# A change to a kernel

A Trainium2 kernel in raw Bass. Each change is traced through the code before it is run; then its result is given, and at the end why.

## The inputs

From the reference program:

~~~python
D_MODEL = 1024
BATCH = 1
SEQ = 256
DEPTH = 2
GRID_W = 64
CTX_LEN = 256
N_MOD = 6
EPS = 1e-6
D_CONV = D_MODEL // 2
CONV_WIDTH = 31
D_POOL = D_MODEL // 2
POOL_WINDOWS = (2, 4, 8, 16)
POOL_GROUP = D_POOL // len(POOL_WINDOWS)
EVEN_IN = 2 * D_CONV + D_POOL
EVEN_MIX = D_CONV + D_POOL
MLA_HEADS = 4
Q_LORA = D_MODEL // 4
KV_LORA = D_MODEL // 8
QK_NOPE = 128
QK_ROPE = 64
V_HEAD = 128
DIFF_HEADS = 4
DIFF_QK = 64
DIFF_V = 128
DIFF_QK_COLS = DIFF_HEADS * 2 * DIFF_QK
Q_COLS = Q_LORA + DIFF_QK_COLS
KV_COLS = KV_LORA + QK_ROPE + DIFF_QK_COLS + DIFF_HEADS * DIFF_V
ODD_IN = Q_COLS + KV_COLS
ODD_MIX = MLA_HEADS * V_HEAD + DIFF_HEADS * DIFF_V
MLA_SCALE = (QK_NOPE + QK_ROPE) ** -0.5
DIFF_SCALE = DIFF_QK ** -0.5
ROPE_BASE = 10000.0
Q_BLOCK = 128
N_EXPERTS = 32
N_GROUPS = 8
EXPERTS_PER_GROUP = N_EXPERTS // N_GROUPS
TOP_K = 2
D_EXPERT = 256
N_EVEN = (DEPTH + 1) // 2
N_ODD = DEPTH // 2
kernel_name = "hybrid_conv_pool_mla_diffattn_moe_dit"
~~~

The reference program's inputs, by name, type and shape:

~~~text
x: float32 [1, 256, 1024]
c: float32 [1, 1024]
ctx: float32 [1, 256, 1024]
c_ctx: float32 [1024]
mod_w: float32 [2, 1024, 6144]
mod_b: float32 [2, 6144]
norm_g: float32 [2, 2, 1024]
even_w_in: float32 [1, 1024, 1536]
conv_dw_w: float32 [1, 31, 512]
conv_dw_b: float32 [1, 512]
conv_ln_g: float32 [1, 512]
conv_ln_b: float32 [1, 512]
pool_w: float32 [1, 4, 128, 128]
pool_scale: float32 [1, 512]
even_w_out: float32 [1, 1024, 1024]
odd_w_in: float32 [1, 1024, 1984]
mla_g_cq: float32 [1, 256]
mla_w_uq: float32 [1, 256, 768]
mla_g_ckv: float32 [1, 128]
mla_w_ukv: float32 [1, 128, 1024]
qk_g_mla: float32 [1, 2, 192]
qk_g_diff: float32 [1, 2, 64]
diff_lambda: float32 [1, 4, 64]
diff_sub_g: float32 [1, 128]
odd_w_out: float32 [1, 1024, 1024]
router_w: float32 [1024, 32]
router_b: float32 [32]
moe_w_gate: float32 [2, 32, 1024, 256]
moe_w_up: float32 [2, 32, 1024, 256]
moe_w_down: float32 [2, 32, 256, 1024]
~~~

## The kernel

This version passes the check below. Parts that the changes do not touch are left out, as marked.

~~~python
from contextlib import ExitStack
import math
import numpy as np
import concourse.bass as bass
from concourse import mybir
P = 128
D = 1024
KC = D // P
NT = 4
HALF = 256
TOK = 512
N_MOD = 6
EPS = 1e-6
TAPS = 31
PADC = TAPS // 2
PADP = 8
WINDOWS = (2, 4, 8, 16)
GROUPS = 8
EPG = 4
EXPERTS = 32
DE = 256
ST = 64
RING = 6
LAM_INIT = 0.8 - 0.6 * math.exp(-0.3)
MLA_SCALE = (128 + 64) ** -0.5
DIFF_SCALE = 64 ** -0.5
ALU = mybir.AluOpType
ACT = mybir.ActivationFunctionType
AX = mybir.AxisListType
F32 = mybir.dt.float32
U32 = mybir.dt.uint32
I32 = mybir.dt.int32
def moe_plan(layer):
    tokens = TOK if layer == 0 else HALF
    c = 2 if layer == 0 else 1
    over = (tokens - c * ST) // ST
    return tokens // P, c, over, GROUPS * c + over
CONST = {}
# ... lines 39 to 44 left out
NCONST = _at
def constants():
    a = np.zeros((P, NCONST), np.float32)
    def put(name, v):
        lo, hi = CONST[name]
        a[:, lo:hi] = v
# ... lines 51 to 73 left out
R_MODB, R_NORM = 0, 96
R_TAPS = 128
R_CCTX, R_C, R_DWB, R_LNG, R_LNB, R_PSC, R_GCQ, R_GCKV, R_SUBG, R_QN, R_KN = (
    256, 264, 272, 276, 280, 284, 288, 290, 291, 292, 293)
NROWS3 = 38
B_RB, B_QKM, B_QKD, B_LAM = 0, 32, 416, 544
NB = 800
# ... lines 81 to 98 left out
OIN = [(960, 1472), (1472, 1984), (768, 960), (0, 256), (256, 768)]
def generator_kernel(nc, a, out):
    STREAM, MOE_AT = stream_plan()
    where = {u: n for n, u in enumerate(STREAM)}
    with ExitStack() as ctx:
        def sb(name, shape, dt=F32):
            return ctx.enter_context(nc.sbuf_tensor(name, shape, dt))
        sems = {}
        def sem(name):
            if name not in sems:
                sems[name] = ctx.enter_context(nc.semaphore(name))
            return sems[name]
# ... lines 111 to 119 left out
        X = sb("X", [P, NT, D])
        ring = sb("ring", [P, RING, 4096])
        hT = sb("hT", [P, KC, TOK])
        B = sb("B", [P, 4096])
        GB = sb("GB", [P, 2, D])
        MR = sb("MR", [P, 2, 512])
        rows = MR[:, 0, 0:384].rearrange("p (b d) -> p b d", b=3)
        WORK = sb("WORK", [P, 8704])
        small = sb("small", [P, 860])
        smalli = sb("smalli", [P, 40], U32)
        bank = [ctx.enter_context(nc.psum_tensor(f"bank{i}", [P, 512], F32)) for i in range(8)]
        h2d = nc.dram_tensor("h2_rows", (TOK, D), F32, kind="Internal").ap()
        yd = nc.dram_tensor("y_rows", (22 * ST, D), F32, kind="Internal").ap()
        def C(name, lo=0, hi=None):
            s, e = CONST[name]
            return cst[:, s + lo:(e if hi is None else s + hi)]
        ident = C("ident")
        used = [0]
        def cut(n):
            used[0] += n
            return small[:, used[0] - n:used[0]]
        ss = cut(4)
        rstd = cut(4)
        XS = B[:, :].rearrange("p (i d) -> p i d", i=NT)
        mixT = B[:, :].rearrange("p (m t) -> p m t", m=8)
        def slot(n, w=512):
            return ring[:, n % RING, 0:8 * w].rearrange("p (k n) -> p k n", k=8)
        def loaded(eng, n):
            eng.wait_ge(sem(f"weights_in{n % RING}"), 32 * (n // RING + 1))
        def passed(eng):
            eng.sem_inc(sem("passed"), 1)
        def load_sources(u):
# ... lines 152 to 179 left out
        def expert_sources(L, e, n, what):
            if what == "gu":
                s = slot(n)
                return [(s[:, :, 256 * i:256 * i + 256],
                         a[name][L, e].rearrange("(k p) n -> p k n", p=P)) for i, name in enumerate(("moe_w_gate", "moe_w_up"))]
            d = ring[:, n % RING, :].rearrange("p (x f n) -> p x f n", x=2, f=2)
            return [(d[:, i], a["moe_w_down"][L, e + i].rearrange("(f p) n -> p f n", p=P)) for i in (0, 1)]
        def routing(L):
            nt, c, over, ntile = moe_plan(L)
            base = used[0]
            r = {}
            for name, w in (("score", nt * 32), ("biased", nt * 32), ("hl", nt * 16 * 2), ("m12", nt * 8 * 3), ("gs", nt * 8),
                            ("gm", nt), ("G", nt * 8), ("sel4", nt * 8), ("w4", nt * 8), ("wsum", nt), ("winv", nt),
                            ("sc1", nt * 8), ("rank", nt), ("q", nt), ("m", nt), ("tile", nt), ("isov", nt), ("tmp", nt * 2), ("ov", 8),
                            ("excl", 8), ("posf", nt), ("gov", 8)):
                r[name] = cut(w)
            used[0] = base
            return r
        ITEMS = ([("kd", t, 0) for t in range(4)] + [("vd", t, 0) for t in range(4)] + [("ckv", t, 0) for t in range(4)]
                 + [("ql", t, 0) for t in (2, 3)] + [("qd", t, 0) for t in (2, 3)]
                 + [("qm", t, p) for t in (2, 3) for p in (0, 1)] + [("kvm", t, p) for t in range(4) for p in (0, 1)])
        UNITS = [(d, h, t) for d in (0, 1) for h in range(4) for t in range(2)]
# ... lines 202 to 206 left out
        XG = [wk[0:ST, 2112 + 1024 * i:3136 + 1024 * i] for i in (0, 1)]
        HG = [wk[:, 4160 + 512 * i:4672 + 512 * i].rearrange("p (k s) -> p k s", k=KC) for i in (0, 1)]
        SG = [wk[:, 5184 + 256 * i:5440 + 256 * i] for i in (0, 1)]
        T1 = [wk[:, 5696 + 256 * i:5952 + 256 * i] for i in (0, 1)]
        HE = [wk[:, 6208 + 256 * i:6464 + 256 * i] for i in (0, 1)]
        HET = [wk[:, 6720 + 256 * i:6976 + 256 * i].rearrange("p (f s) -> p f s", f=2) for i in (0, 1)]
        YO = [wk[:, 7232 + 512 * i:7744 + 512 * i] for i in (0, 1)]
        YP = wk[:, 0:2288].rearrange("p (m s t) -> p m s t", m=4, s=2)
        PP = wk[:, 2288:2288 + 2176].rearrange("p (g s t) -> p g s t", g=4, s=2)
        CV = wk[:, 4464:4464 + 2048].rearrange("p (m t) -> p m t", m=4)
        ACC = [wk[:, 6512 + 512 * i:7024 + 512 * i] for i in (0, 1)]
        SGL = [wk[:, 7536 + 512 * i:8048 + 512 * i] for i in (0, 1)]
        TA = GB[:, 0, 0:544].rearrange("p (s t) -> p s t", s=2)
        TB = GB[:, 1, 0:544].rearrange("p (s t) -> p s t", s=2)
        LNS = hT[:, 0:4, :]
# ... lines 222 to 224 left out
        class Chain:
            def __init__(self, eng, name):
                self.eng, self.s, self.n = eng, sem(name), 0
            def __call__(self, ins):
                self.n += 1
                ins.then_inc(self.s, 1)
                self.eng.wait_ge(self.s, self.n)
        block = ctx.enter_context(nc.Block())
        MOD_ORDER = [u for u in STREAM if u[0] == "mod"]
        def freed(n):
            u = STREAM[n]
            if u[0] == "mod":
                return "mod_mm", MOD_ORDER.index(u) + 1
            if u[0] == "win":
                return ("value_mm", 2 * u[1] + 2) if u[1] < 2 else ("pool_mm", 4)
            if u[0] == "wout":
                return "out_mm", 8 * u[1] + (u[2] + 1) * (4, 2)[u[1]]
            if u[0] == "oin":
                return "proj_mm", 1 + max(i for i, it in enumerate(ITEMS) if it[0] == ("kd", "vd", "ckv", "ql", "qd")[u[1]])
            if u[0] == "lora":
                return "proj_mm", len(ITEMS)
            c = moe_plan(u[1])[1]
            if u[0] == "gu":
                return f"gu_done_{c - 1}", 16 * u[1] + u[2] // 2 + 1
            return f"down_done_{c - 1}", 16 * u[1] + u[2] + 1
        QN = [wk[:, 512 * i:512 * i + 512] for i in (0, 1)]
        SQ = [wk[:, 1024 + 512 * i:1536 + 512 * i] for i in (0, 1)]
        KR = wk[:, 2048:2304].rearrange("p (t d) -> p t d", t=4)
# ... lines 253 to 258 left out
        PT = [wk[:, 6912 + 512 * i:7424 + 512 * i] for i in (0, 1)]
        RA = wk[:, 6912:7424]
        OR = [wk[:, 7936 + 128 * i:8064 + 128 * i] for i in (0, 1)]
        RT = [wk[:, 8192 + 128 * i:8320 + 128 * i] for i in (0, 1)]
        kTn = hT[:, 0:4, :]
        VM = hT[:, 4:8, :]
        kdT = B[:, 0:2048].rearrange("p (h t) -> p h t", h=4)
        oT = B[:, 2048:4096].rearrange("p (c t) -> p c t", c=8)
        VD = X[:, 0:2, :].rearrange("p a (b d) -> p (a b) d", b=2)
        EX = GB[:, :, :].rearrange("p a (b d) -> p a b d", b=2)
# ... lines 269 to 280 left out
        OUTT = [wk[:, 6512 + 512 * i:7024 + 512 * i] for i in (0, 1)]
        def count(i, kinds):
            return sum(it[0] in kinds for it in ITEMS[:i])
        NORMED = ("kd", "ckv", "ql", "qd", "qm", "kvm")
        BLOCKS = {"kd": 4, "qd": 4, "ckv": 1, "ql": 2, "qm": 3, "kvm": 3}
# ... lines 286 to 360 left out
            def probs(i):
                pe.wait_ge(sem("probs_ready"), i + 1)
                if i:
                    pe.wait_ge(sem("pt_done"), i)
                for c in range(4):
                    mm = pe.transpose(bank[4][:, c * P:(c + 1) * P], EX[:, i % 2, 0, c * P:(c + 1) * P], ident)
                mm.then_inc(sem("probs_turned"), 1)
            def values(i):
                d, h, t = UNITS[i]
                pe.wait_ge(sem("pt_done"), i + 1)
                if i:
                    pe.wait_ge(sem("o_rows"), i)
                v = VD if d else VM
                for c in range(4):
                    mm = pe.matmul(bank[5][:, 0:P], PT[i % 2][:, c * P:(c + 1) * P], v[:, c, h * P:(h + 1) * P], start=c == 0, stop=c == 3)
                mm.then_inc(sem("pv_mm"), 1)
            def turn_o(i):
                pe.wait_ge(sem("o_rows"), i + 1)
                if i:
                    pe.wait_ge(sem("o_cols"), i)
                pe.transpose(bank[6][:, 0:P], OR[i % 2], ident).then_inc(sem("o_turned"), 1)
# ... lines 382 to 389 left out
        def attention_scalar(act):
# ... lines 391 to 442 left out
            def exps(i):
                d = UNITS[i][0]
                act.wait_ge(sem("max_done"), i + 1)
                if i >= 2:
                    act.wait_ge(sem("probs_turned"), i - 1)
                for m in range(1 + d):
                    ins = act.activation(EX[:, i % 2, m, :], bank[2 * (i % 2) + m][:, :], ACT.Exp, bias=nb[:, 2 * (i % 2) + m:2 * (i % 2) + m + 1],
                                         scale=(MLA_SCALE, DIFF_SCALE)[d], accum_out=es[:, 2 * (i % 2) + m:2 * (i % 2) + m + 1])
                ins.then_inc(sem("exp_done"), 1)
            def o_cols(i):
                d, h, t = UNITS[i]
                act.wait_ge(sem("o_turned"), i + 1)
                scale = subs[:, 0:1] if d else 1.0
                act.activation(oT[:, 4 * d + h, t * P:(t + 1) * P], bank[6][:, 0:P], ACT.Identity, scale=scale).then_inc(sem("o_cols"), 1)
            for i in range(n_units + 2):
# ... lines 458 to 461 left out
                if 0 <= i - 1 < n_units:
                    act.wait_ge(sem("probs_turned"), i)
                    if i - 1 >= 2:
                        act.wait_ge(sem("pv_mm"), i - 2)
                    act.activation(PT[(i - 1) % 2], bank[4][:, :], ACT.Copy).then_inc(sem("pt_done"), 1)
                    if UNITS[i - 1][0]:
                        j = (i - 1) % 2
# ... lines 469 to 472 left out
        def moe_scalar(act, L, gate_rows, experts):
            nt, c, over, ntile = moe_plan(L)
            act.wait_ge(sem("logits"), L + 1)
            act.activation(routing(L)["score"], bank[2][:, 0:nt * 32], ACT.Sigmoid).then_inc(sem("scored"), 1)
            for i in range(2 * nt):
                act.wait_ge(sem("h2_turned"), 8 * L + i + 1)
                act.activation(B[:, 512 * i:512 * i + 512], bank[3 + i % 2][:, :], ACT.Copy).then_inc(sem("h2_rows"), 1)
            gate_rows(f"m{L}", (0, 1) if L == 0 else (1,))
            experts(L)
            overflow_scalar(act, L)
        def overflow_count(eng, L):
            eng.wait_ge(sem("slots_ready"), L + 1)
            return eng.value_load(smalli[0:1, 33:34], min_val=0, max_val=moe_plan(L)[2])
        gu_over = hT[:, :, :]
        dn_over = B[:, :].rearrange("p (x f n) -> p x f n", x=2, f=2)
        def overflow_scalar(act, L):
            n = overflow_count(act, L)
            with act.If(n > 0):
                act.sem_inc(sem(f"over_rows{L}"), 1)
                with act.Fori(0, n) as j:
                    for q in range(2):
                        act.wait_ge(sem(f"over_gu{L}"), 4 * j + 2 * q + 3)
                        act.activation(SG[0], bank[1][:, 0:DE], ACT.Sigmoid).then_inc(sem(f"over_sg{L}"), 1)
                        act.wait_ge(sem(f"over_he_turned{L}"), 2 * j + q + 1)
                        act.activation(HET[0].rearrange("p f s -> p (f s)"), bank[3][:, 0:DE], ACT.Copy).then_inc(sem(f"over_het{L}"), 1)
                    act.wait_ge(sem(f"over_down{L}"), 2 * j + 3)
                    act.activation(YO[0], bank[5][:, :], ACT.Copy).then_inc(sem(f"over_rows{L}"), 1)
            with act.Else():
                act.nop()
            act.nop()
# ... lines 503 to 556 left out
        def overflow_pool(pool, L):
            c = moe_plan(L)[1]
            n = overflow_count(pool, L)
            with pool.If(n > 0):
                with pool.Fori(0, n) as j:
                    pool.tensor_copy(smalli[0:ST, 34:35], smalli[0:ST, bass.ds(j + (4 + 8 * c), 1)]).then_inc(sem(f"over_index{L}"), 1)
                    pool.wait_ge(sem(f"over_index{L}"), j + 1)
                    passed(pool)
# ... lines 565 to 588 left out
        def nth(tag):
            return ("a0", "m0", "a1", "m1").index(tag)
        def gates_before(tag):
            return {"a0": 0, "m0": 4, "a1": 8, "m1": 10}[tag]
        def x_tiles(tag):
            return (2, 3) if tag == "m1" else (0, 1, 2, 3)
        def norm_of(tag):
            return int(tag[1]), int(tag[0] == "m"), 3 * int(tag[0] == "m")
        def stream_cols(tag):
            return [(1, 0, 256)] if tag == "m1" else [(0, 0, 256), (1, 256, 512)]
        @block.sync
        def _(sp):
            def load(n, pairs):
                if n >= RING:
                    s, v = freed(n - RING)
                    sp.wait_ge(sem(s), v)
                for dst, src in pairs:
                    sp.dma_start(dst, src).then_inc(sem(f"weights_in{n % RING}"), 16)
            for n, u in enumerate(STREAM):
                if u[0] not in ("gu", "down"):
                    load(n, load_sources(u))
                elif n < MOE_AT[u[1]] + RING:
                    load(n, expert_sources(u[1], u[2] * (2 if u[0] == "down" else 1), n, u[0]))
                elif n == MOE_AT[u[1]] + RING:
                    L = u[1]
                    _, c, _, _ = moe_plan(L)
                    m0 = MOE_AT[L]
                    with sp.Fori(1, GROUPS) as g:
                        for j in range(RING):
                            q, kind = j // 3, ("gu", "gu", "down")[j % 3]
                            done = "down_done" if kind == "down" else "gu_done"
                            sp.wait_ge(sem(f"{done}_{c - 1}"), 16 * L + 2 * g + (q - 1))
                            e = g * EPG + 2 * q + (j % 3 if kind == "gu" else 0)
                            for dst, src in expert_sources(L, e, m0 + j, kind):
                                sp.dma_start(dst, src).then_inc(sem(f"weights_in{(m0 + j) % RING}"), 16)
        @block.tensor
        def _(pe):
# ... lines 626 to 632 left out
            def mod(u):
                i = nmod[0]
                nmod[0] += 1
                n = where[u]
                w = slot(n)
                loaded(pe, n)
                for k in range(KC):
                    mm = pe.matmul(bank[6][32 * (k % 4):32 * (k % 4) + 32, :], cs[:, k, :], w[:, k, :],
                                   start=k < 4, stop=k >= 4)
                mm.then_inc(sem("mod_mm"), 1)
                pe.wait_ge(sem("mod_rows"), i + 1)
                if i:
                    pe.wait_ge(sem("mod_cols"), i)
                for c in range(4):
                    mm = pe.matmul(bank[7][:, 2 * c:2 * c + 2], MR[:, i % 2, c * P:(c + 1) * P], C("sel"), start=True, stop=True)
                mm.then_inc(sem("mod_turned"), 1)
            def turn_x(tag, tiles):
                w = len(tiles)
                pe.wait_ge(sem("xs"), 4 * nth(tag) + w)
                for k in range(KC):
                    if k >= 2:
                        pe.wait_ge(sem(f"ht_{k % 2}"), 4 * nth(tag) + k // 2)
                    for j, t in enumerate(tiles):
                        mm = pe.transpose(bank[k % 2][:, j * P:(j + 1) * P], XS[:, t, k * P:(k + 1) * P], ident)
                    mm.then_inc(sem("turned"), 1)
            def gates(tag, L, v, streams):
                n = 0
                for s in streams:
                    for h in range(2):
                        if n >= 2:
                            pe.wait_ge(sem("gate_rows"), gates_before(tag) + n - 1)
                        for c in range(4):
                            mm = pe.matmul(bank[4 + n % 2][:, c * P:(c + 1) * P],
                                           mods[:, L, v, 4 * h + c, s:s + 1].to_broadcast([P, P]), ident, start=True, stop=True)
                        mm.then_inc(sem("gate_mms"), 1)
                        n += 1
            def project_out(L, lhs, tiles):
                for h in range(2):
                    n = where[("wout", L, h)]
                    w = slot(n)
                    loaded(pe, n)
                    for j, t in enumerate(tiles):
                        i = h * len(tiles) + j
                        if i >= 2:
                            pe.wait_ge(sem("out_used"), 8 * L + i - 1)
                        for k in range(KC):
                            mm = pe.matmul(bank[i % 2][:, :], lhs(k, j), w[:, k, :], start=k == 0, stop=k == KC - 1)
                        mm.then_inc(sem("out_mm"), 1)
            def route(L):
# ... lines 682 to 699 left out
                G = routing(L)["G"]
# ... lines 701 to 708 left out
                for t in range(nt):
                    mm = pe.matmul(bank[6][:, 0:5 * ntile], onehot[:, t * P:(t + 1) * P],
                                   brhs[:, t * 5 * ntile:(t + 1) * 5 * ntile], start=t == 0, stop=t == nt - 1)
                mm.then_inc(sem("slots"), 1)
                pe.wait_ge(sem("h2_rows"), 8 * L + 2 * nt)
            def experts(L):
                nt, c, over, ntile = moe_plan(L)
                m0 = MOE_AT[L]
                pe.wait_ge(sem("slots_ready"), L + 1)
                with pe.Fori(0, GROUPS) as g:
                    for s in range(c):
                        pe.wait_ge(sem(f"gathered_{s}"), 128 * L + 16 * g + 16)
                        if s:
                            pe.wait_ge(sem(f"hg_{s - 1}"), 8 * L + g + 1)
                        passed(pe)
                        for k in range(KC):
                            mm = pe.transpose(bank[0][:, k * ST:(k + 1) * ST], XG[s][:, k * P:(k + 1) * P], ident[0:ST, 0:ST])
                        mm.then_inc(sem(f"hg_turned_{s}"), 1)
                    for q in range(2):
                        for s in range(c):
                            if q == 0:
                                pe.wait_ge(sem(f"hg_{s}"), 8 * L + g + 1)
                            if s == 0:
                                for x in range(2):
                                    n = m0 + 3 * q + x
                                    pe.wait_ge(sem(f"weights_in{n % RING}"), 32 * g + 32 * (n // RING + 1))
                            pe.wait_ge(sem(f"he_{s}"), 16 * L + 2 * g + q + 1)
                            for k in range(KC):
                                for x in range(2):
                                    mm = pe.matmul(bank[1 + s][ST * x:ST * x + ST, :], HG[s][:, k, :],
                                                   slot(m0 + 3 * q + x)[:, k, :], start=k == 0, stop=k == KC - 1)
                            mm.then_inc(sem(f"gu_done_{s}"), 1)
                        n = m0 + 3 * q + 2
                        pe.wait_ge(sem(f"weights_in{n % RING}"), 32 * g + 32 * (n // RING + 1))
                        dn = ring[:, n % RING, :].rearrange("p (x f n) -> p x f n", x=2, f=2)
                        for s in range(c):
                            pe.wait_ge(sem(f"he_{s}"), 16 * L + 2 * g + q + 2)
                            for f in range(2):
                                mm = pe.transpose(bank[3 + s][:, f * P:(f + 1) * P], HE[s][:, f * P:(f + 1) * P], ident)
                            mm.then_inc(sem(f"he_turned_{s}"), 1)
                        for s in range(c):
                            pe.wait_ge(sem(f"het_{s}"), 16 * L + 2 * g + q + 1)
                            if q == 0:
                                pe.wait_ge(sem(f"y_rows_{s}"), 8 * L + g + 1)
                            for f in range(2):
                                for x in range(2):
                                    for h in range(2):
                                        mm = pe.matmul(bank[5 + s][ST * h:ST * h + ST, :], HET[s][:, f, ST * x:ST * x + ST],
                                                       dn[:, x, f, 512 * h:512 * h + 512],
                                                       start=q == 0 and f == 0 and x == 0, stop=q == 1 and f == 1 and x == 1)
                            mm.then_inc(sem(f"down_done_{s}"), 1)
            for v in (0, 1):
                for h in (0, 1):
                    mod(("mod", 0, v, h))
            turn_x("a0", range(4))
# ... lines 764 to 837 left out
        def _(act):
# ... lines 839 to 852 left out
            def square_rows(tag):
                if tag == "a0":
                    act.wait_ge(sem("x_in"), 64)
                else:
                    act.wait_ge(sem(f"x_done_{tag}"), 1)
                for t in x_tiles(tag):
                    if tag == "a1" and t:
                        act.wait_ge(sem("x_done_a1"), t + 1)
                    act.activation(hT[:, 2 * t:2 * t + 2, :].rearrange("p k t -> p (k t)"), X[:, t, :], ACT.Square,
                                   accum_out=ss[:, t:t + 1]).then_inc(sem("ss"), 1)
            def mod_rows(i):
                act.wait_ge(sem("mod_mm"), i + 1)
                act.activation(MR[:, i % 2, :], bank[6][:, :], ACT.Copy).then_inc(sem("mod_rows"), 1)
                _, L, v, h = MOD_ORDER[i]
                act.wait_ge(sem("mod_turned"), i + 1)
                for c in range(4):
                    r = R_MODB + 48 * L + 8 * v + 4 * h + c
                    ins = act.activation(mods[:, L, v, 4 * h + c, :], bank[7][:, 2 * c:2 * c + 2], ACT.Identity, bias=par[:, r:r + 1])
                ins.then_inc(sem("mod_cols"), 1)
            def hcols(tag):
                L, n, v = norm_of(tag)
                act.wait_ge(sem("gsc"), 2 * L + n + 1)
                for k in range(0, KC, 2):
                    act.wait_ge(sem("turned"), 8 * nth(tag) + k + 1)
                    for s, lo, hi in stream_cols(tag):
                        ins = act.activation(hT[:, k, lo:hi], bank[0][:, lo:hi], ACT.Identity,
                                             bias=mods[:, L, v, k, s:s + 1], scale=gsc[:, L, n, k, s:s + 1])
                    ins.then_inc(sem("ht_0"), 1)
            def gate_rows(tag, streams):
                n = 0
                for s in streams:
                    for h in range(2):
                        act.wait_ge(sem("gate_mms"), gates_before(tag) + n + 1)
                        act.activation(GB[:, s, 512 * h:512 * h + 512], bank[4 + n % 2][:, :], ACT.Copy)\
                           .then_inc(sem("gate_rows"), 1)
                        n += 1
            def experts(L):
                nt, c, over, ntile = moe_plan(L)
                with act.Fori(0, GROUPS) as g:
                    for q in range(2):
                        for s in range(c):
                            act.wait_ge(sem(f"gu_done_{s}"), 16 * L + 2 * g + q + 1)
                            act.activation(SG[s], bank[1 + s][:, 0:DE], ACT.Sigmoid).then_inc(sem(f"sg_{s}"), 1)
                        for s in range(c):
                            act.wait_ge(sem(f"he_turned_{s}"), 16 * L + 2 * g + q + 1)
                            act.activation(HET[s].rearrange("p f s -> p (f s)"), bank[3 + s][:, 0:DE], ACT.Copy)\
                               .then_inc(sem(f"het_{s}"), 1)
                    for s in range(c):
                        act.wait_ge(sem(f"down_done_{s}"), 16 * L + 2 * g + 2)
                        act.wait_ge(sem(f"y_free_{s}"), 8 * L + g + 1)
                        act.activation(YO[s], bank[5 + s][:, :], ACT.Copy).then_inc(sem(f"y_rows_{s}"), 1)
            square_rows("a0")
            for i in range(4):
                mod_rows(i)
            hcols("a0")
# ... lines 908 to 943 left out
        def attention_vector(dve, link):
# ... lines 945 to 949 left out
            red(lam[:, 0:2], lamp.rearrange("p (a d) -> p a d", a=2), AX.X, ALU.add).then_inc(sem("lam_dots"), 1)
            ts(subs[:, 0:1], par[:, R_SUBG:R_SUBG + 1], 1.0 - LAM_INIT, None, ALU.mult).then_inc(sem("sub_scale"), 1)
            def rope(rows_, n, t, out_):
                r4 = rows_.rearrange("p (n a d) -> p n a d", n=n, a=2)
# ... lines 954 to 964 left out
            for i, (kind, t, p) in enumerate(ITEMS):
# ... lines 966 to 990 left out
                if kind == "kvm":
                    two = src[:, :].rearrange("p (h d) -> p h d", h=2)[:, :, 0:P]
                    tt(qn[:, 0:256].rearrange("p (h d) -> p h d", h=2), two, rb_, ALU.mult).then_inc(sem("item_dve"), 1)
                    tt(rt.rearrange("p (h d) -> p h d", h=2), KR[:, t, :].unsqueeze(1).to_broadcast([P, 2, 64]),
                       r.unsqueeze(2).to_broadcast([P, 2, 64]), ALU.mult).then_inc(sem("rows_done"), 1)
# ... lines 996 to 1018 left out
            for i in range(n_units + 1):
                if i < n_units:
# ... lines 1021 to 1025 left out
                    link(ins)
                    ts(nb[:, o:o + 1 + d], mx[:, o:o + 1 + d], -(MLA_SCALE, DIFF_SCALE)[d], None, ALU.mult).then_inc(sem("max_done"), 1)
                if i:
                    j = i - 1
# ... lines 1030 to 1047 left out
                    if j >= 2:
                        dve.wait_ge(sem("o_turned"), j - 1)
                    ts(OR[j % 2], bank[5][:, 0:P], scale, None, ALU.mult).then_inc(sem("o_rows"), 1)
        @block.vector
        def _(dve):
# ... lines 1053 to 1067 left out
            def norm_scale(L, n):
                dve.wait_ge(sem("mod_cols"), 12 * L + (4 if n == 0 else 10))
                g = par[:, R_NORM + 16 * L + 8 * n:R_NORM + 16 * L + 8 * n + 8]
                for s in range(2):
                    ins = dve.scalar_tensor_tensor(out=gsc[:, L, n, :, s], in0=mods[:, L, 3 * n + 1, :, s], scalar=1.0, in1=g, op0=ALU.add, op1=ALU.mult)
                ins.then_inc(sem("gsc"), 1)
            def norm_rows(tag):
                L, n, v = norm_of(tag)
                dve.wait_ge(sem("rstd"), nth(tag) + 1)
                for t in x_tiles(tag):
                    ts(XS[:, t, :], X[:, t, :], rstd[:, t:t + 1], None, ALU.mult).then_inc(sem("xs"), 1)
                dve.wait_ge(sem("gsc"), 2 * L + n + 1)
                for k in range(1, KC, 2):
                    dve.wait_ge(sem("turned"), 8 * nth(tag) + k + 1)
                    for s, lo, hi in stream_cols(tag):
                        ins = ts(hT[:, k, lo:hi], bank[1][:, lo:hi], gsc[:, L, n, k, s:s + 1], mods[:, L, v, k, s:s + 1], ALU.mult, ALU.add)
                    ins.then_inc(sem("ht_1"), 1)
            def add_out(L, streams):
                nj = 2 * len(streams)
                dve.wait_ge(sem("gate_rows"), gates_before(f"a{L}") + 2 * len(streams))
                for h in range(2):
                    for j in range(nj):
                        i = h * nj + j
                        dve.wait_ge(sem("out_mm"), 8 * L + i + 1)
                        if i >= 2:
                            dve.wait_ge(sem("x_added"), 8 * L + i - 1)
                        tt(OUTT[i % 2], bank[i % 2][:, :], GB[:, streams[j // 2], 512 * h:512 * h + 512], ALU.mult).then_inc(sem("out_used"), 1)
            def route(L):
# ... lines 1096 to 1117 left out
                G = r["G"]
# ... lines 1119 to 1161 left out
                ex, gid = r["tmp"][:, 0:nt], r["tmp"][:, nt:2 * nt]
                link(dve.scalar_tensor_tensor(out=ex, in0=gid, scalar=-float(c), in1=ex, op0=ALU.mult, op1=ALU.add))
                link(dve.scalar_tensor_tensor(out=ex, in0=ex, scalar=7.0 * c, in1=r["isov"], op0=ALU.add, op1=ALU.mult))
                link(dve.scalar_tensor_tensor(out=r["tile"], in0=gid, scalar=float(c), in1=r["q"], op0=ALU.mult, op1=ALU.add))
                link(tt(r["tile"], r["tile"], ex, ALU.add))
                link(dve.scalar_tensor_tensor(out=r["posf"], in0=r["tile"], scalar=float(ST), in1=r["m"], op0=ALU.mult, op1=ALU.add))
                dve.tensor_copy(smalli[:, 0:nt], r["posf"])
                for t in range(nt):
                    ts(onehot[:, t * P:(t + 1) * P], C("iota64"), r["m"][:, t:t + 1], None, ALU.is_equal)
                    o = t * 5 * ntile
                    ts(brhs[:, o:o + ntile], C("iota", 0, ntile), r["tile"][:, t:t + 1], C("tok", t, t + 1), ALU.is_equal, ALU.mult)
                    for e in range(4):
                        ins = ts(brhs[:, o + (e + 1) * ntile:o + (e + 2) * ntile], C("iota", 0, ntile), r["tile"][:, t:t + 1],
                                 w4[:, 4 * t + e:4 * t + e + 1], ALU.is_equal, ALU.mult)
                ins.then_inc(sem("onehot"), 1)
                link(tt(r["excl"], r["excl"], r["ov"], ALU.add))
                link(tt(big[:, 0:8 * over].rearrange("p (j g) -> p j g", g=8), r["excl"].unsqueeze(1).to_broadcast([P, over, 8]),
                        C("iota", 0, over).unsqueeze(2).to_broadcast([P, over, 8]), ALU.is_le))
                link(red(r["gov"][:, 0:over], big[:, 0:8 * over].rearrange("p (j g) -> p j g", g=8), AX.X, ALU.add))
                ts(smalli[:, 26:26 + over], r["gov"][:, 0:over], float(GROUPS - 1), None, ALU.min)
                dve.tensor_copy(smalli[:, 33:34], r["excl"][:, 7:8])
                dve.wait_ge(sem("slots"), L + 1)
                for x in range(2):
                    dve.tensor_copy(cwt[ST * x:ST * x + ST, 0:2 * ntile].rearrange("p (n q) -> p q n", q=2),
                                    bank[6][ST * x:ST * x + ST, ntile:5 * ntile].rearrange("p (q x n) -> p x q n", q=2, x=2)[:, x])
                dve.tensor_copy(smalli[:, 4:4 + ntile], bank[6][:, 0:ntile]).then_inc(sem("slots_ready"), 1)
            def experts(L):
                nt, c, over, ntile = moe_plan(L)
                dve.wait_ge(sem("slots_ready"), L + 1)
                with dve.Fori(0, GROUPS) as g:
                    for s in range(c):
                        dve.wait_ge(sem(f"hg_turned_{s}"), 8 * L + g + 1)
                        dve.tensor_copy(HG[s].rearrange("p k s -> p (k s)"), bank[0][:, :]).then_inc(sem(f"hg_{s}"), 1)
                    for q in range(2):
                        for s in range(c):
                            dve.wait_ge(sem(f"sg_{s}"), 16 * L + 2 * g + q + 1)
                            dve.scalar_tensor_tensor(out=T1[s], in0=SG[s], scalar=cwt[:, bass.ds(2 * c * g + (2 * s + q), 1)],
                                                     in1=bank[1 + s][:, 0:DE], op0=ALU.mult, op1=ALU.mult).then_inc(sem(f"t1_{s}"), 1)
                            dve.wait_ge(sem(f"t1_{s}"), 16 * L + 2 * g + q + 1)
                            dve.tensor_tensor(HE[s], T1[s], bank[1 + s][:, DE:2 * DE], ALU.mult).then_inc(sem(f"he_{s}"), 1)
            def add_moe(L):
                nt = moe_plan(L)[0]
                dve.wait_ge(sem("gate_rows"), gates_before(f"m{L}") + (4, 2)[L])
                for j in range(nt):
                    t = j if L == 0 else 2 + j
                    yg = B[:, j * D:(j + 1) * D]
                    dve.wait_ge(sem("y_gathered"), 64 * L + 16 * nt)
                    link(tt(yg, yg, GB[:, t // 2, :], ALU.mult))
                    tt(X[:, t, :], X[:, t, :], yg, ALU.add).then_inc(sem("x_done_a1" if L == 0 else "x_done_end"), 1)
# ... lines 1211 to 1240 left out
            for t in range(NT):
                ts(LNS[:, t, :], bank[t][:, :], mv[:, 2 * t:2 * t + 1], lrs[:, t:t + 1], ALU.subtract, ALU.mult).then_inc(sem("ln_rows"), 1)
            for m in range(4):
                dve.wait_ge(sem("ln_sig"), m + 1)
# ... lines 1245 to 1263 left out
        def _(pool):
# ... lines 1265 to 1277 left out
            def power(dst, src, n, scale, name):
                link(pool.tensor_scalar(dst, src, scale, EPS, ALU.mult, ALU.add))
                pool.tensor_tensor(dst, dst, C("half", 0, 1).to_broadcast([P, n]), ALU.pow).then_inc(sem(name), 1)
            def rstd_of(tag):
                t = x_tiles(tag)
                pool.wait_ge(sem("ss"), 4 * nth(tag) + len(t))
                power(rstd[:, t[0]:], ss[:, t[0]:], len(t), 1.0 / D, "rstd")
            def add_out(L, tiles):
                for h in range(2):
                    for j, t in enumerate(tiles):
                        i = h * len(tiles) + j
                        pool.wait_ge(sem("out_used"), 8 * L + i + 1)
                        x = X[:, t, 512 * h:512 * h + 512]
                        pool.tensor_tensor(x, x, OUTT[i % 2], ALU.add).then_inc(sem("x_added"), 1)
                pool.wait_ge(sem("x_added"), 8 * L + 2 * len(tiles))
                pool.sem_inc(sem(f"x_done_m{L}"), 1)
            def experts(L):
                nt, c, over, ntile = moe_plan(L)
                for t in range(nt):
                    pool.wait_ge(sem("h2_rows"), 8 * L + 2 * t + 2)
                    pool.dma_start(h2d[t * P:(t + 1) * P, :], B[:, t * D:(t + 1) * D]).then_inc(sem("h2_stored"), 16)
                pool.wait_ge(sem("h2_stored"), 64 * L + 16 * nt)
                pool.wait_ge(sem("slots_ready"), L + 1)
                def store(g):
                    for s in range(c):
                        pool.wait_ge(sem(f"y_rows_{s}"), 8 * L + g + 2)
                        r = (g * c + s) * ST
                        for h in range(2):
                            pool.dma_start(yd[r:r + ST, 512 * h:512 * h + 512], YO[s][ST * h:ST * h + ST, :]).then_inc(sem(f"y_stored_{s}"), 16)
                    for s in range(c):
                        pool.wait_ge(sem(f"y_stored_{s}"), 256 * L + 32 * g + 32)
                        pool.sem_inc(sem(f"y_free_{s}"), 1)
                for g in range(GROUPS):
                    for s in range(c):
                        if g:
                            pool.wait_ge(sem(f"hg_turned_{s}"), 8 * L + g)
                        i = 4 + g * c + s
                        pool.indirect_dma_start(XG[s], None, h2d[:, :], bass.IndirectOffsetOnAxis(ap=smalli[0:ST, i:i + 1], axis=0))\
                            .then_inc(sem(f"gathered_{s}"), 16)
                    if g:
                        store(g - 1)
                store(GROUPS - 1)
                if L == 0:
                    pool.wait_ge(sem("y_filled"), 48)
                overflow_pool(pool, L)
                for j in range(nt):
                    pool.indirect_dma_start(B[:, j * D:(j + 1) * D], None, yd[:, :], bass.IndirectOffsetOnAxis(ap=smalli[:, j:j + 1], axis=0))\
                        .then_inc(sem("y_gathered"), 16)
# ... lines 1326 to 1378 left out
_INS = ["x", "c", "ctx", "c_ctx", "mod_w", "mod_b", "norm_g", "even_w_in", "conv_dw_w", "conv_dw_b", "conv_ln_g", "conv_ln_b",
        "pool_w", "pool_scale", "even_w_out", "odd_w_in", "mla_g_cq", "mla_w_uq", "mla_g_ckv", "mla_w_ukv", "qk_g_mla", "qk_g_diff",
        "diff_lambda", "diff_sub_g", "odd_w_out", "router_w", "router_b", "moe_w_gate", "moe_w_up", "moe_w_down"]
def kernel(**inputs):
# ... lines 1383 to 1386 left out
    for name in _INS + ["const"]:
        v = constants() if name == "const" else np.ascontiguousarray(inputs[name])
        arrays[f"in_{name}"] = v
        aps[name] = nc.dram_tensor(f"in_{name}", v.shape, mybir.dt.from_np(v.dtype), kind="ExternalInput").ap()
    out = nc.dram_tensor("latents", (1, HALF, D), F32, kind="ExternalOutput").ap()
# ... lines 1392 to 1395 left out
~~~

## The check

Each version is built for the chip and then run in the instruction-level simulator with its race detector on. The run must end, and the outputs must be finite and agree with the reference within bounds. A version can fail by a data race, a semaphore race, a deadlock, NaN or inf, wrong values, a read of memory that it has not written, or a refusal by the build. The simulator fills memory that was never written with NaN and refuses most reads of bytes that still belong to an earlier tile.

## Change 1, to the kernel above

~~~diff
--- before.py
+++ after.py
@@ -126,7 +126,7 @@
         rows = MR[:, 0, 0:384].rearrange("p (b d) -> p b d", b=3)
         WORK = sb("WORK", [P, 8704])
         small = sb("small", [P, 860])
-        smalli = sb("smalli", [P, 40], U32)
+        smalli = sb("smalli", [P, 48], U32)
         bank = [ctx.enter_context(nc.psum_tensor(f"bank{i}", [P, 512], F32)) for i in range(8)]
         h2d = nc.dram_tensor("h2_rows", (TOK, D), F32, kind="Internal").ap()
         yd = nc.dram_tensor("y_rows", (22 * ST, D), F32, kind="Internal").ap()
@@ -243,10 +243,9 @@
                 return "proj_mm", 1 + max(i for i, it in enumerate(ITEMS) if it[0] == ("kd", "vd", "ckv", "ql", "qd")[u[1]])
             if u[0] == "lora":
                 return "proj_mm", len(ITEMS)
-            c = moe_plan(u[1])[1]
             if u[0] == "gu":
-                return f"gu_done_{c - 1}", 16 * u[1] + u[2] // 2 + 1
-            return f"down_done_{c - 1}", 16 * u[1] + u[2] + 1
+                return "gu_done", 16 * u[1] + u[2] // 2 + 1
+            return "down_done", 16 * u[1] + u[2] + 1
         QN = [wk[:, 512 * i:512 * i + 512] for i in (0, 1)]
         SQ = [wk[:, 1024 + 512 * i:1536 + 512 * i] for i in (0, 1)]
         KR = wk[:, 2048:2304].rearrange("p (t d) -> p t d", t=4)
@@ -480,6 +479,23 @@
             gate_rows(f"m{L}", (0, 1) if L == 0 else (1,))
             experts(L)
             overflow_scalar(act, L)
+        def group_loop(eng, L, body, skipped):
+            c = moe_plan(L)[1]
+            with eng.Fori(0, GROUPS) as g:
+                if c == 1:
+                    body(g, (0,), None)
+                else:
+                    two = eng.value_load(smalli[0:1, bass.ds(g + 40, 1)], min_val=0, max_val=1)
+                    with eng.If(two > 0):
+                        body(g, (0, 1), None)
+                    with eng.Else():
+                        body(g, (0,), skipped)
+        def expert_slot_freed(eng, L, done, v):
+            for s in range(moe_plan(L)[1]):
+                eng.wait_ge(sem(f"{done}_{s}"), v)
+        def bump(eng, names):
+            for name, n in names:
+                eng.sem_inc(sem(name), n)
         def overflow_count(eng, L):
             eng.wait_ge(sem("slots_ready"), L + 1)
             return eng.value_load(smalli[0:1, 33:34], min_val=0, max_val=moe_plan(L)[2])
@@ -601,7 +617,10 @@
             def load(n, pairs):
                 if n >= RING:
                     s, v = freed(n - RING)
-                    sp.wait_ge(sem(s), v)
+                    if s in ("gu_done", "down_done"):
+                        expert_slot_freed(sp, STREAM[n - RING][1], s, v)
+                    else:
+                        sp.wait_ge(sem(s), v)
                 for dst, src in pairs:
                     sp.dma_start(dst, src).then_inc(sem(f"weights_in{n % RING}"), 16)
             for n, u in enumerate(STREAM):
@@ -611,13 +630,12 @@
                     load(n, expert_sources(u[1], u[2] * (2 if u[0] == "down" else 1), n, u[0]))
                 elif n == MOE_AT[u[1]] + RING:
                     L = u[1]
-                    _, c, _, _ = moe_plan(L)
                     m0 = MOE_AT[L]
                     with sp.Fori(1, GROUPS) as g:
                         for j in range(RING):
                             q, kind = j // 3, ("gu", "gu", "down")[j % 3]
                             done = "down_done" if kind == "down" else "gu_done"
-                            sp.wait_ge(sem(f"{done}_{c - 1}"), 16 * L + 2 * g + (q - 1))
+                            expert_slot_freed(sp, L, done, 16 * L + 2 * g + (q - 1))
                             e = g * EPG + 2 * q + (j % 3 if kind == "gu" else 0)
                             for dst, src in expert_sources(L, e, m0 + j, kind):
                                 sp.dma_start(dst, src).then_inc(sem(f"weights_in{(m0 + j) % RING}"), 16)
@@ -715,8 +733,8 @@
                 nt, c, over, ntile = moe_plan(L)
                 m0 = MOE_AT[L]
                 pe.wait_ge(sem("slots_ready"), L + 1)
-                with pe.Fori(0, GROUPS) as g:
-                    for s in range(c):
+                def body(g, tiles, skipped):
+                    for s in tiles:
                         pe.wait_ge(sem(f"gathered_{s}"), 128 * L + 16 * g + 16)
                         if s:
                             pe.wait_ge(sem(f"hg_{s - 1}"), 8 * L + g + 1)
@@ -725,7 +743,7 @@
                             mm = pe.transpose(bank[0][:, k * ST:(k + 1) * ST], XG[s][:, k * P:(k + 1) * P], ident[0:ST, 0:ST])
                         mm.then_inc(sem(f"hg_turned_{s}"), 1)
                     for q in range(2):
-                        for s in range(c):
+                        for s in tiles:
                             if q == 0:
                                 pe.wait_ge(sem(f"hg_{s}"), 8 * L + g + 1)
                             if s == 0:
@@ -741,12 +759,14 @@
                         n = m0 + 3 * q + 2
                         pe.wait_ge(sem(f"weights_in{n % RING}"), 32 * g + 32 * (n // RING + 1))
                         dn = ring[:, n % RING, :].rearrange("p (x f n) -> p x f n", x=2, f=2)
-                        for s in range(c):
+                        for s in tiles:
                             pe.wait_ge(sem(f"he_{s}"), 16 * L + 2 * g + q + 2)
+                            if skipped and q == 0:
+                                bump(pe, skipped)
                             for f in range(2):
                                 mm = pe.transpose(bank[3 + s][:, f * P:(f + 1) * P], HE[s][:, f * P:(f + 1) * P], ident)
                             mm.then_inc(sem(f"he_turned_{s}"), 1)
-                        for s in range(c):
+                        for s in tiles:
                             pe.wait_ge(sem(f"het_{s}"), 16 * L + 2 * g + q + 1)
                             if q == 0:
                                 pe.wait_ge(sem(f"y_rows_{s}"), 8 * L + g + 1)
@@ -757,6 +777,7 @@
                                                        dn[:, x, f, 512 * h:512 * h + 512],
                                                        start=q == 0 and f == 0 and x == 0, stop=q == 1 and f == 1 and x == 1)
                             mm.then_inc(sem(f"down_done_{s}"), 1)
+                group_loop(pe, L, body, [("hg_turned_1", 1), ("gu_done_1", 2), ("he_turned_1", 2), ("down_done_1", 2)])
             for v in (0, 1):
                 for h in (0, 1):
                     mod(("mod", 0, v, h))
@@ -887,20 +908,25 @@
                            .then_inc(sem("gate_rows"), 1)
                         n += 1
             def experts(L):
-                nt, c, over, ntile = moe_plan(L)
-                with act.Fori(0, GROUPS) as g:
+                if L == 0:
+                    act.activation(YO[1], X[:, 0, 0:512], ACT.Copy).then_inc(sem("filler"), 1)
+                    act.wait_ge(sem("filler"), 1)
+                def body(g, tiles, skipped):
                     for q in range(2):
-                        for s in range(c):
+                        for s in tiles:
                             act.wait_ge(sem(f"gu_done_{s}"), 16 * L + 2 * g + q + 1)
                             act.activation(SG[s], bank[1 + s][:, 0:DE], ACT.Sigmoid).then_inc(sem(f"sg_{s}"), 1)
-                        for s in range(c):
+                        for s in tiles:
                             act.wait_ge(sem(f"he_turned_{s}"), 16 * L + 2 * g + q + 1)
                             act.activation(HET[s].rearrange("p f s -> p (f s)"), bank[3 + s][:, 0:DE], ACT.Copy)\
                                .then_inc(sem(f"het_{s}"), 1)
-                    for s in range(c):
+                    for s in tiles:
                         act.wait_ge(sem(f"down_done_{s}"), 16 * L + 2 * g + 2)
                         act.wait_ge(sem(f"y_free_{s}"), 8 * L + g + 1)
                         act.activation(YO[s], bank[5 + s][:, :], ACT.Copy).then_inc(sem(f"y_rows_{s}"), 1)
+                    if skipped:
+                        bump(act, skipped)
+                group_loop(act, L, body, [("sg_1", 2), ("het_1", 2), ("y_rows_1", 1)])
             square_rows("a0")
             for i in range(4):
                 mod_rows(i)
@@ -1166,6 +1192,8 @@
                 link(tt(r["tile"], r["tile"], ex, ALU.add))
                 link(dve.scalar_tensor_tensor(out=r["posf"], in0=r["tile"], scalar=float(ST), in1=r["m"], op0=ALU.mult, op1=ALU.add))
                 dve.tensor_copy(smalli[:, 0:nt], r["posf"])
+                if c == 2:
+                    ts(smalli[:, 40:48], bank[5][:, 64:72], float(ST), None, ALU.is_gt)
                 for t in range(nt):
                     ts(onehot[:, t * P:(t + 1) * P], C("iota64"), r["m"][:, t:t + 1], None, ALU.is_equal)
                     o = t * 5 * ntile
@@ -1186,19 +1214,22 @@
                                     bank[6][ST * x:ST * x + ST, ntile:5 * ntile].rearrange("p (q x n) -> p x q n", q=2, x=2)[:, x])
                 dve.tensor_copy(smalli[:, 4:4 + ntile], bank[6][:, 0:ntile]).then_inc(sem("slots_ready"), 1)
             def experts(L):
-                nt, c, over, ntile = moe_plan(L)
+                c = moe_plan(L)[1]
                 dve.wait_ge(sem("slots_ready"), L + 1)
-                with dve.Fori(0, GROUPS) as g:
-                    for s in range(c):
+                def body(g, tiles, skipped):
+                    for s in tiles:
                         dve.wait_ge(sem(f"hg_turned_{s}"), 8 * L + g + 1)
                         dve.tensor_copy(HG[s].rearrange("p k s -> p (k s)"), bank[0][:, :]).then_inc(sem(f"hg_{s}"), 1)
                     for q in range(2):
-                        for s in range(c):
+                        for s in tiles:
                             dve.wait_ge(sem(f"sg_{s}"), 16 * L + 2 * g + q + 1)
                             dve.scalar_tensor_tensor(out=T1[s], in0=SG[s], scalar=cwt[:, bass.ds(2 * c * g + (2 * s + q), 1)],
                                                      in1=bank[1 + s][:, 0:DE], op0=ALU.mult, op1=ALU.mult).then_inc(sem(f"t1_{s}"), 1)
                             dve.wait_ge(sem(f"t1_{s}"), 16 * L + 2 * g + q + 1)
                             dve.tensor_tensor(HE[s], T1[s], bank[1 + s][:, DE:2 * DE], ALU.mult).then_inc(sem(f"he_{s}"), 1)
+                    if skipped:
+                        bump(dve, skipped)
+                group_loop(dve, L, body, [("hg_1", 1), ("t1_1", 2), ("he_1", 2)])
             def add_moe(L):
                 nt = moe_plan(L)[0]
                 dve.wait_ge(sem("gate_rows"), gates_before(f"m{L}") + (4, 2)[L])
@@ -1310,6 +1341,7 @@
                 for g in range(GROUPS):
                     for s in range(c):
                         if g:
+                            pool.wait_ge(sem(f"gathered_{s}"), 128 * L + 16 * g)
                             pool.wait_ge(sem(f"hg_turned_{s}"), 8 * L + g)
                         i = 4 + g * c + s
                         pool.indirect_dma_start(XG[s], None, h2d[:, :], bass.IndirectOffsetOnAxis(ap=smalli[0:ST, i:i + 1], axis=0))\
~~~

### Trace

1. Hunks in order.
- `smalli` grows from 40 to 48 U32 columns, 32 bytes per partition.
- `freed` returns bare "gu_done" and "down_done"; `expert_slot_freed` waits on every tile's semaphore, in `load` and in the SP loop.
- `group_loop` loads `smalli[0, 40+g]` on PE, ACT and DVE and takes tiles (0,1), or (0,) with bumps. `bump` issues plain `sem_inc`.
- PE body: tile loops become `tiles`; its bumps come after the `he_0` wait at q=0.
- ACT: a filler write of `YO[1]`; bumps of `sg_1`, `het_1`, `y_rows_1`.
- DVE route: `smalli[:, 40:48]` from `bank[5][:, 64:72] > 64`. DVE body: bumps of `hg_1`, `t1_1`, `he_1`.
- Pool: a `gathered_s` wait before each regather.

2. Plan numbers. L=0: tokens 512, c=2, over (512-128)//64=6, ntile 22. L=1: c=1, so `body(g, (0,), None)` runs with no load. Only L=0 branches. The new columns 40..47 are clear of 4..25 (tiles), 26..31, 33 and 34.

3. Flag legality and first read. DVE may read fp32 PSUM; the output is in SBUF. The lines that fill `bank[5][:, 64:72]` are left out. DVE writes the flags before the instruction that raises `onehot`, and again before `slots_ready`. PE and DVE wait `slots_ready` before loading.

4. Does ACT load the flag too early? Its `experts` has no `slots_ready` wait. ACT first does `gate_rows`, waiting on `gate_mms`. PE's `route` ends with `h2_rows >= 2*nt`, after the slot matmuls, which read `onehot` and `brhs`. The main call order and the `onehot` wait are left out, but gates use bank 4, which that final `h2_rows` wait frees, so gates after route is the consistent order. Then `gate_mms` follows `onehot`, which follows the flag write. No failure is shown here.

5. PE bumps. The Trainium skill's PSUM page warns that a sequencer increment can fire before earlier engine work completes. Could `down_done_1` of g-1 still be pending? The bump follows `he_0 >= 2g+2`, raised by DVE from this group's gu matmuls; the TensorE page says MATMULs complete in program order. So all earlier PE increments have landed. After a skipped g=0: `hg_turned_1`=1, `gu_done_1`=2, `he_turned_1`=2, `down_done_1`=2, equal to the full path. At g=7: 8, 16, 16, 16. Counts agree.

6. Weight ring. At g=3, q=0, SP waits for both `gu_done_0` and `gu_done_1` at 5. The early bump covers tile 1, while tile 0's attached increment covers the real read. Down slots work the same way, so the early bump releases nothing.

7. DVE bumps. Earlier `he_1` increments precede this group's `t1_0` wait on a FIFO engine. A skipped g adds 2, so the next group's first wait, `he_1 >= 2(g+1)+1`, sees 2g+3 including the initial 1 implied by the old waits. `bank[0]` was read only for `HG[0]`, and `hg_0` was waited. Closed.

8. ACT bumps. They come after `down_done_0 >= 2g+2`, which depends on `het_0` of this group, behind any older `YO[1]` copy in ACT's FIFO. `y_rows_1` becomes g+2, and pool stores `YO[1]`. Is that memory written? The filler copies X rows, already ordered by ACT's earlier `square_rows` wait, and waits for itself. The stored rows are an empty tile that no token position names. Skipping `y_free_1` is harmless: the next real write of `YO[1]` waits `y_free_1 >= g+1`, raised after the store landed. No NaN and no overwrite during a store.

9. Gathers into `XG[1]`. In the old code PE waited for `gathered_1` each group. The skipped body has tiles (0,), so this wait disappears. Pool still issues the gather for s=1 in every group. For g=1 it now waits `gathered_1 >= 16`, and for g=7 `>= 112`, so successive gathers into one buffer are ordered and PE's next `gathered_1` wait has one meaning. That covers groups 0 to 6.

10. What waits for the gather of g=7? It raises `gathered_1` to 128. If group 7 is full, PE waits 128. If it is skipped, no printed line does: `store(6)` and `store(7)` wait on `y_rows_s` and `y_stored_s`, then pool goes to `y_filled`, overflow and the `y_gathered` DMAs. L=1 uses only `gathered_0`. The remainder of `overflow_pool` is left out.

11. Is `XG[1]` touched later? It is `wk[0:64, 3136:4160]`. Layer 1 attention reuses `wk`: QN, SQ, KR up to 2304 and PT from 6912 are printed; the definitions between them are left out, and that interval covers `XG[1]`. Could the later y gathers order it? They are on the same queue, but the DMA page says that neither a queue nor an engine orders two DMAs' writes; only the completion semaphore does. A wait on `y_gathered` therefore does not cover it.

12. Is group 7 skipped? Its flag is count > 64. The 512 tokens spread over 8 groups average exactly 64, so a count of 64 or less is about as likely as not, and likelier with uneven routing. The data decides it.

13. Space: `smalli` grows by 32 bytes per partition, so the sum is skipped.

14. Forecast. Semaphore counts, weight release and the empty-tile store close. The open place is the last `XG[1]` gather, which a skipped group 7 leaves unordered with later WORK accesses. The likely failure is a data race, conditional on group 7 being small and on a left-out access; otherwise the version passes.

Verdict before the run: it fails with a data race (chance of passing: 46 in 100).

### Result

The version passed the check.

## Why change 1 passed

A near version failed with a data race:

~~~text
PsumBankConflict: PSUM bank conflict (core 0): DVE READ(bank5) and the earlier PE WRITE(bank5) both use PSUM bank 5, partitions 0-31, and nothing orders them: the earlier instruction is PE instruction #655 and engine DVE is only synchronized with PE instructions through #645.
Prior Instruction I-1111 :  PE Matmult out=[dt.float32@bank5_set+128:[[512, 128], [1, 128]]] in=[dt.float32@cst_set:[[786, 128], [1, 128]], dt.float32@mods_set+90:[[192, 128], [0, 128]]] start_tensor_calc=True stop_tensor_calc=True tile_size=(128, 128) tile_position=(0, 0) 
[cut]
~~~

From that version to this one:

~~~diff
--- before.py
+++ after.py
@@ -1193,4 +1193,6 @@
                 link(dve.scalar_tensor_tensor(out=r["posf"], in0=r["tile"], scalar=float(ST), in1=r["m"], op0=ALU.mult, op1=ALU.add))
                 dve.tensor_copy(smalli[:, 0:nt], r["posf"])
+                if c == 2:
+                    ts(smalli[:, 40:48], bank[5][:, 64:72], float(ST), None, ALU.is_gt)
                 for t in range(nt):
                     ts(onehot[:, t * P:(t + 1) * P], C("iota64"), r["m"][:, t:t + 1], None, ALU.is_equal)
@@ -1207,6 +1209,4 @@
                 ts(smalli[:, 26:26 + over], r["gov"][:, 0:over], float(GROUPS - 1), None, ALU.min)
                 dve.tensor_copy(smalli[:, 33:34], r["excl"][:, 7:8])
-                if c == 2:
-                    ts(smalli[:, 40:48], bank[5][:, 64:72], float(ST), None, ALU.is_gt)
                 dve.wait_ge(sem("slots"), L + 1)
                 for x in range(2):
@@ -1342,4 +1342,5 @@
                     for s in range(c):
                         if g:
+                            pool.wait_ge(sem(f"gathered_{s}"), 128 * L + 16 * g)
                             pool.wait_ge(sem(f"hg_turned_{s}"), 8 * L + g)
                         i = 4 + g * c + s
~~~

The easiest place to break is the new read `ts(smalli[:, 40:48], bank[5][:, 64:72], ...)`. PE soon reuses that bank: `gates` writes `bank[4 + n % 2][:, c * P:(c + 1) * P]`, which is bank 5 at n=1.

In the near version the read stood below `ins.then_inc(sem("onehot"), 1)`. PE could then run the slot matmuls, pass the `h2_rows` wait, which ACT meets, and start the gates without DVE having read bank 5. The message names that pair: a DVE READ of bank 5 and a PE Matmult at `bank5_set+128` with a `mods_set` operand, the c=1 gate block. DVE was synchronized only through PE #645; the write is #655.

Here the read precedes the instruction that raises `onehot`. The slot matmuls read `onehot` and `brhs`; PE's wait for them is not printed, but the pass fits it. Per the Trainium skill's PSUM page, VectorE's queue is strict FIFO, so the read is ahead of that increment and the gates come after it.

The rule comes from the message and that page: two engines on one bank and quadrant need an order, whatever the columns. The read's columns 64 to 71 and the write's from 128 do not overlap, yet they conflict.

On a chip. No chip run of this version is shown, and a pass in the simulator leaves that open.

The trace in hindsight. Steps 10, 11 and 14 went wrong. Step 11 says "A wait on `y_gathered` therefore does not cover it". The Trainium skill's DMA page says more: the semaphore increment is strongly ordered and lands after every earlier write from that SDMA engine, and on SWDGE all 16 engines post it.

The last `XG[1]` gather is issued by Pool before `store(6)`, and Pool then waits `y_stored_s` at full count. `add_moe` also waits `y_gathered` at `64 * L + 16 * nt` before raising `x_done_a1`. Both printed waits are for DMAs that Pool issues after that gather. Whether the simulator credits this, or group 7 was simply full, no run shows.

Steps 3 and 4 asked who writes the flag's source and when it is loaded, but never which later write reuses bank 5. `bank[4 + n % 2]` in `gates` printed that risk. Step 4's chain from the flag write to `onehot` to the gates does close it, though it was drawn for the flag load.

To carry over. When a change adds a late read of a PSUM bank, find the next writer of that bank on another engine and check that the read precedes the increment which releases that writer. Before calling a SWDGE transfer unwaited, check whether a later full-count wait on the same queue covers it.
